# A change to a kernel

A Trainium2 kernel in raw Bass. Each change is traced through the code before it is run; then its result is given, and at the end why.

## The inputs

From the reference program:

~~~python
D_MODEL = 1024
BATCH = 1
SEQ = 1024
DEPTH = 1
DEC_BATCH = 1
DEC_SEQ = 256
PAST_LEN = 128
N_META = 16
HEAD_DIM = 64
N_HEADS = 8
N_KV_HEADS = 2
Q_PER_KV = N_HEADS // N_KV_HEADS
ATTN_W = N_HEADS * HEAD_DIM
KV_W = N_KV_HEADS * HEAD_DIM
REC_W = D_MODEL // 2
REC_BLOCKS = 8
REC_BW = REC_W // REC_BLOCKS
MIX_W = ATTN_W + REC_W
IN_COLS = ATTN_W + 2 * KV_W + 2 * REC_W
CONV_W = 4
CONV_LEFT = 2
RG_C = 8.0
WINDOW = 128
ATTN_BLK = 128
ROT_DIM = HEAD_DIM // 4
ROPE_THETA = 500000.0
N_GROUPS = 4
EXP_PER_GROUP = 8
N_EXPERTS = N_GROUPS * EXP_PER_GROUP
TOP_K = 2
D_EXPERT = D_MODEL // 2
MOE_BLK = 256
EPS = 1e-6
kernel_name = 'hymba_rglru_swa_hier_moe_encoder'
~~~

The reference program's inputs, by name, type and shape:

~~~text
x_prompt: float32 [1, 1024, 1024]
x_sample: float32 [1, 256, 1024]
meta_tokens: float32 [16, 1024]
ln_mix_g: float32 [1, 1024]
w_in: float32 [1, 1024, 1792]
conv_w: float32 [1, 4, 512]
conv_b: float32 [1, 512]
w_rgate_fwd: float32 [1, 8, 64, 64]
b_rgate_fwd: float32 [1, 512]
w_igate_fwd: float32 [1, 8, 64, 64]
b_igate_fwd: float32 [1, 512]
lam_fwd: float32 [1, 512]
w_rgate_bwd: float32 [1, 8, 64, 64]
b_rgate_bwd: float32 [1, 512]
w_igate_bwd: float32 [1, 8, 64, 64]
b_igate_bwd: float32 [1, 512]
lam_bwd: float32 [1, 512]
attn_sink: float32 [1, 8]
g_attn_out: float32 [1, 512]
g_rec_out: float32 [1, 512]
w_out: float32 [1, 1024, 1024]
ln_ffn_g: float32 [1, 1024]
w_router_grp: float32 [1, 1024, 4]
b_router_grp: float32 [1, 4]
w_router_exp: float32 [1, 1024, 32]
b_router_exp: float32 [1, 32]
w_exp_gate: float32 [1, 32, 1024, 512]
w_exp_up: float32 [1, 32, 1024, 512]
w_exp_down: float32 [1, 32, 512, 1024]
ln_final_g: float32 [1024]
~~~

## The kernel

This version passes the check below. Parts that the changes do not touch are left out, as marked.

~~~python
import math
from contextlib import ExitStack
import numpy as np
import concourse.bass as bass
from concourse import mybir
F32 = mybir.dt.float32
F32R = mybir.dt.float32r
I32 = mybir.dt.int32
U32 = mybir.dt.uint32
ALU = mybir.AluOpType
ACT = mybir.ActivationFunctionType
AX = mybir.AxisListType
P = 128
D = 1024
META = 16
SEQS = (1024, 256)
REAL = sum(SEQS)
NB = REAL // P
COLS = META + REAL
KD = D // P
HEADS = 8
# ... lines 22 to 24 left out
FT = REC // P
FTILES = 14
NCH = 3
CH = COLS // NCH
BANK = 512
EXP = 32
# ... lines 31 to 35 left out
RING = 2
# ... lines 37 to 40 left out
XRW = 2 + T0 + 1 + 2 + T1 + 1
RW = XRW - 3
# ... lines 43 to 51 left out
def done(t):
    return t + 1 + RING
# ... lines 54 to 57 left out
        self.nc, self.at, self.next, self.end = nc, at, start, start + size
    def take(self, name, shape, dt=F32):
        tensor = self.nc.alloc_sbuf_tensor_at(name, shape, dt, offset=self.next)
        self.at[name] = self.next
        self.next += -(-4 * math.prod(shape[1:]) // 32) * 32
        assert self.next <= self.end, name
        return tensor
def encoder(nc, a, out):
    top = ExitStack()
    with top:
        def sem(name):
            return top.enter_context(nc.semaphore(name))
# ... lines 70 to 77 left out
        def keep(name, shape, dt=F32):
            return top.enter_context(nc.sbuf_tensor(name, shape, dt))
        counts = keep("counts", [P, EXP])
        iota_e = keep("iota_e", [P, EXP])
        ident = keep("ident", [P, P])
        eps_t = keep("eps_t", [P, 1])
        with ExitStack() as mixer:
            at = {}
            def mk(name, shape, dt=F32):
                at[name] = -(-nc.sbuf_base // 32) * 32
                return mixer.enter_context(nc.sbuf_tensor(name, shape, dt))
            mk.at = at
            feat = mk("feat", [P, 2 * FT, COLS])
            k_pre = mk("k_pre", [P, COLS])
            v_tok = mk("v_tok", [P, (NB + 2) * P])
            v_small = mk("v_small", [META, P])
            ps = mixer.enter_context(nc.psum_tensor("ps", [P, 8, BANK], F32))
            block = mixer.enter_context(nc.Block())
            early, cleared_later = ExitStack(), []
            def early_sem(name):
                cleared_later.append(early.enter_context(nc.semaphore(name)))
                return cleared_later[-1]
            projected = project(nc, early_sem, sem, block, mk, ps, a, feat, k_pre, v_tok, v_small, ident, eps_t, iota_e, list_dram, h2_dram,
                                late_dram, k_dram)
            yg, q_pre = feat[:, 0:FT, :], feat[:, FT:2 * FT, :]
            rec = yg[:, :, META:COLS]
            planned = plan_tensors(nc, at, sem, block, projected)
            table, table_in = planned["table"], planned["table_in"]
            recycled = sem("recycled")
            last = mix(nc, mixer, sem, block, at, ps, a, projected, cleared_later, recycled, q_pre, rec, k_dram, v_tok, v_small, ident, eps_t, iota_e,
                       counts, h2_dram, u_dram, list_dram)
            early.close()
            make_table, store_table = plan(nc, sem, planned, counts, table_dram)
            experts(nc, mixer, sem, block, at, ps, a, last, ident, eps_t, table, table_in, make_table, store_table, recycled, list_dram, u_dram, h2_dram, late_dram, out)
# ... lines 112 to 118 stand in the diff
    w_raw = [sb(f"w_raw{s}", [P, KD, P]) for s in range(RING)]
    w_hi = [sb(f"w_hi{s}", [P, KD, P], F32R) for s in range(RING)]
    w_lo = [sb(f"w_lo{s}", [P, KD, P], F32R) for s in range(RING)]
    r_g = sb("r_g", [P, RW])
    i_g = sb("i_g", [P, RW])
    t_g = sb("t_g", [P, RW])
    a_g = sb("a_g", [P, RW])
    h_g = sb("h_g", [P, RW])
    xn = [r_g[:, 0:D], i_g[:, 0:D]]
# ... lines 128 to 134 stand in the diff
    k_hi = nc.alloc_sbuf_tensor_at("k_hi", [P, COLS], F32R, offset=mk.at["r_g"])
    k_lo = nc.alloc_sbuf_tensor_at("k_lo", [P, COLS], F32R, offset=mk.at["i_g"])
    vecs = sb("vecs", [P, FT, 11])
# ... lines 138 to 140 left out
    ssq = [sb(f"ssq{s}", [P, 1]) for s in range(RING)]
    rms = [sb(f"rms{s}", [P, 1]) for s in range(RING)]
    rstd = [sb(f"rstd{s}", [P, 1]) for s in range(RING)]
    tr = [ps[:, 0:2, :], ps[:, 2:4, :]]
    ps_r, ps_i = ps[:, 2:5, :], ps[:, 5:8, :]
# ... lines 146 to 150 left out
    x_arrived = [sem(f"x_arrived{s}") for s in range(RING)]
    w_arrived = [sem(f"w_arrived{s}") for s in range(RING)]
# ... lines 153 to 163 left out
    w_lo_done = sem("w_lo_done")
    proj_done = sem("proj_done")
    proj_out = sem("proj_out")
# ... lines 167 to 170 left out
    conv_done = sem("conv_done")
# ... lines 172 to 182 left out
    gelu_done = sem("gelu_done")
# ... lines 184 to 189 left out
    k_summed = sem("k_summed")
    k_hi_done = sem("k_hi_done")
    k_lo_done = sem("k_lo_done")
    k_stored = lasting_sem("k_stored")
    v_turned = sem("v_turned")
    v_out = sem("v_out")
# ... lines 196 to 204 left out
    def one(tensor, j, lo, hi):
        return tensor[:, bass.ds(j, 1), lo:hi].rearrange("p o c -> p (o c)")
    def vec(ft, j):
        return one(vecs, ft, j, j + 1)
    @block.sync
    def _(sp):
        sp.dma_start(ident[:, :], a["ident"]).then_inc(consts_in, 16)
# ... lines 212 to 223 left out
        sp.dma_start(h2_dram[REAL:ROWS, :], zeros).then_inc(fill_dma, 16)
        with sp.Fori(0, 4) as i:
            load_x(2 * i + 2, 0)
            load_x(2 * i + 3, 1)
        load_x(NB, 0)
        def load_w(f, s):
# ... lines 230 to 236 stand in the diff
            sp.dma_start(late_dram[b * P:(b + 1) * P, :], zeros).then_inc(fill_dma, 16)
        def load_gates(k):
            sp.wait_ge(gates_done, 4 * k + 1)
            sp.dma_start(gates[:, :, :], a["gates"][bass.ds(k, 1), :, :, :].rearrange("o p g c -> p (o g) c")
# ... lines 241 to 249 stand in the diff
        pool.iota(iota_e[:, :], pattern=[[1, EXP]], base=0, channel_multiplier=0,
                  allow_small_or_imprecise_dtypes=True).then_inc(fills, 1)
        pool.memset(xr[:, :, :], 0.0).then_inc(xr_cleared, 1)
        pool.iota(spare, pattern=[[0, 2 * LINE]], base=REAL, channel_multiplier=1).then_inc(fills, 1)
        pool.wait_ge(xn_done, done(NB))
        pool.dma_start(k_cos, a["cos"]).then_inc(k_tables_in, 16)
        pool.wait_ge(x_turned, done(NB))
# ... lines 257 to 259 left out
        for at in (META, META + P + REAL):
            pool.dma_start(k_dram[:, :, :, at:at + P].bitcast(F32), zeros[:, 0:4 * P].rearrange("p (g h c) -> p g h c", g=2, h=2)
                           ).then_inc(k_stored, 16)
        pool.wait_ge(proj_out, 2 + 2 * NCH)
# ... lines 264 to 266 left out
        pool.wait_ge(v_turned, 1)
        for at in (0, (NB + 1) * P):
            pool.memset(v_tok[:, at:at + P], 0.0).then_inc(v_padded, 1)
        for part, (k, ready) in enumerate(((k_hi, k_hi_done), (k_lo, k_lo_done))):
            pool.wait_ge(ready, 1)
# ... lines 272 to 277 left out
    def _(act):
        act.sem_inc(h_hi_done, RING)
        act.sem_inc(w_hi_done, RING)
        act.sem_inc(proj_out, 2)
# ... lines 282 to 284 left out
        def norm(t, s, round_):
# ... lines 286 to 290 left out
            act.activation(rms[s][0:n, :], ssq[s][0:n, :], ACT.Sqrt, bias=eps_t[0:n, :], scale=1.0 / D).then_inc(rms_done, 1)
        def hi(t, s):
            n = rows(t)
            act.wait_ge(x_turned, done(t))
            act.activation(h_hi[:, :, bass.ds(col(t), n)],
                           tr[s].rearrange("p b (k c) -> p (b k) c", c=P)[:, :, 0:n], ACT.Copy).then_inc(h_hi_done, 1)
        def split_w(f, s, round_):
            act.wait_ge(w_arrived[s], 16 * (round_ + 1))
            if isinstance(f, int) and f == 2:
                act.wait_ge(proj_done, 2 * NCH + 2 * NCH - 1)
            else:
                act.wait_ge(proj_done, NCH * f + NCH)
            act.activation(w_hi[s][:, :, :], w_raw[s][:, :, :], ACT.Copy).then_inc(w_hi_done, 1)
        def evacuate(f, s, c, put):
            act.wait_ge(proj_done, NCH * f + c + 1 + 2 * NCH)
# ... lines 306 to 311 stand in the diff
            def put(bank, c):
                if c == 0:
                    piece(2 + OFF1, bank, 0, META)
                    return piece(2, bank, 0, CH)
                if c == 1:
                    return piece(2 + CH, bank, 0, CH)
                n = T0 - 2 * CH
                piece(2 + 2 * CH, bank, 0, n)
                return piece(2 + OFF1 + META, bank, n, CH - n)
            return put
# ... lines 322 to 325 left out
        split_w(0, 0, 0)
        split_w(1, 1, 0)
        with act.Fori(0, 4) as i:
# ... lines 329 to 338 left out
        for c in range(NCH):
            for f, dst in enumerate((k_pre, v_pre)):
                n = 2 * c + f
                act.wait_ge(proj_done, n + 1 + 2 * NCH)
# ... lines 343 to 375 stand in the diff
            act.activation(r_g[:, :], flat_r[:, 0:RW], ACT.Sigmoid, bias=vec(k, 5 + 2 * d)).then_inc(r_done, 1)
            act.wait_ge(gates_done, 2 * n + 3)
            act.wait_ge(scanned, n + 1)
            act.activation(i_g[:, :], flat_i[:, 0:RW], ACT.Sigmoid, bias=vec(k, 6 + 2 * d)).then_inc(i_done, 1)
            evacuate(f, d, 0, put)
            act.wait_ge(r_done, n + 2)
            if d == 0:
                act.wait_ge(summed, k + 1)
            act.activation(t_g[:, :], r_g[:, :], ACT.Tanh, scale=one(decay, k, d, d + 1)).then_inc(ta_done, 1)
            act.activation(a_g[:, :], r_g[:, :], ACT.Exp, scale=one(ndecay, k, d, d + 1)).then_inc(ta_done, 1)
            act.wait_ge(ta_done, 3 * n + 2)
            act.activation(r_g[:, :], a_g[:, :], ACT.Square).then_inc(ta_done, 1)
# ... lines 388 to 409 stand in the diff
        dve.wait_ge(s_done, n + 2)
        dve.tensor_tensor(i_g[:, :], i_g[:, :], r_g[:, :], ALU.mult).then_inc(u_done, 1)
    def scan(dve, k, d):
        n = 2 * k + d
        dve.wait_ge(u_done, n + 2)
        dve.wait_ge(a_cut, n + 1)
        if d == 0:
            dve.wait_ge(rec_done, 2 * k + 2)
            dve.tensor_tensor_scan(h_g[:, :], a_g[:, :], i_g[:, :], 0.0, ALU.mult, ALU.add).then_inc(scanned, 1)
        else:
            dve.tensor_tensor_scan(t_g[:, ::-1], a_g[:, ::-1], i_g[:, ::-1], 0.0, ALU.mult,
                                   ALU.add).then_inc(scanned, 1)
    def recurrent(dve, k):
        dve.wait_ge(scanned, 2 * k + 3)
        dve.tensor_tensor(h_g[:, :], h_g[:, :], t_g[:, :], ALU.add).then_inc(summed, 1)
        dve.wait_ge(summed, k + 2)
        dve.wait_ge(gelu_done, k + 1)
        for lo_, hi_, at in ((META, T0, META), (OFF1 + META, RW, T0)):
            dst = one(feat, k, at, at + hi_ - lo_)
            dve.tensor_tensor(dst, dst, h_g[:, lo_:hi_], ALU.mult).then_inc(rec_done, 1)
    @block.vector
    def _(dve):
        dve.memset(eps_t[:, :], EPS).then_inc(eps_set, 1)
        dve.sem_inc(xn_done, RING)
        dve.sem_inc(h_lo_done, RING)
        dve.sem_inc(w_lo_done, RING)
# ... lines 436 to 438 left out
        dve.sem_inc(conv_done, 1)
# ... lines 440 to 447 left out
        def lo(t, s):
            n = rows(t)
            dve.wait_ge(h_hi_done, done(t))
            dst = bass.ds(col(t), n)
            dve.tensor_tensor(h_lo[:, :, dst], tr[s].rearrange("p b (k c) -> p (b k) c", c=P)[:, :, 0:n],
                              h_hi[:, :, dst].bitcast(F32), ALU.subtract).then_inc(h_lo_done, 1)
        def split_w(f, s):
            dve.wait_ge(w_hi_done, done(f))
            dve.tensor_tensor(w_lo[s][:, :, :], w_raw[s][:, :, :], w_hi[s][:, :, :].bitcast(F32),
                              ALU.subtract).then_inc(w_lo_done, 1)
# ... lines 458 to 489 left out
        then(dve.scalar_tensor_tensor(out=sp_p, in0=sp_p, scalar=2.0, in1=sp_z, op0=ALU.mult, op1=ALU.mult))
        then(dve.tensor_tensor(sp_p, sp_p, lam_pos, ALU.add))
        then(dve.tensor_scalar(decay, sp_p, 8.0, None, ALU.mult))
# ... lines 493 to 499 stand in the diff
            for j in range(1, 4):
                dve.wait_ge(conv_step, 3 * ft + j)
                dve.scalar_tensor_tensor(out=conv if j < 3 else one(xr, ft, 0, RW), in0=src[j], scalar=vec(ft, j),
                                         in1=conv, op0=ALU.mult, op1=ALU.add).then_inc(conv_step if j < 3 else conv_done, 1)
        split_w(2, 0)
        split_w(3, 1)
        dve.wait_ge(k_tables_in, 32)
        dve.wait_ge(proj_out, 2 + 2 * NCH)
        dve.tensor_tensor(k_cos, k_pre[:, :], k_cos, ALU.mult).then_inc(k_cos_done, 1)
        dve.wait_ge(k_swapped, 16 * len(ROTATED))
        dve.tensor_tensor(k_sin, k_alt, k_sin, ALU.mult).then_inc(k_sin_done, 1)
# ... lines 511 to 529 stand in the diff
            dve.scalar_tensor_tensor(out=t_g[:, :], in0=r_g[:, :], scalar=1.0, in1=t_g[:, :],
# ... lines 531 to 546 stand in the diff
        pe.sem_inc(proj_done, 2 * NCH)
        pe.sem_inc(gates_done, 1)
        pe.wait_ge(consts_in, 32)
        def turn(t, s):
            n = rows(t)
            pe.wait_ge(xn_done, done(t))
            pe.wait_ge(h_lo_done, free(t))
            for k in range(KD):
                mm = pe.transpose(tr[s][:, k // 4, (k % 4) * P:(k % 4) * P + n], xn[s][0:n, k * P:(k + 1) * P],
                                  ident[0:n, 0:n])
            mm.then_inc(x_turned, 1)
        def third(s, c, bank, ks=range(KD)):
            cols = slice(c * CH, (c + 1) * CH)
            for k in ks:
                for n, (w, h) in enumerate(((w_hi, h_hi), (w_hi, h_lo), (w_lo, h_hi))):
                    mm = pe.matmul(ps[:, bank, 0:CH], w[s][:, k, :], h[:, k, cols],
                                   start=(k == 0 and n == 0), stop=(k == KD - 1 and n == 2))
            if ks[-1] == KD - 1:
                mm.then_inc(proj_done, 1)
        def tile(f, s):
            pe.wait_ge(w_lo_done, done(f))
            for c in range(NCH):
                pe.wait_ge(proj_out, NCH * f + c + 1)
                third(s, c, (NCH * s + c) % 2)
        def gate_products(k, d):
            pe.wait_ge(gates_in, 16 * k + 16)
            pe.wait_ge(conv_done, k + 2)
            for bank, g, read in ((ps_r, 2 * d, r_done), (ps_i, 2 * d + 1, i_done)):
                pe.wait_ge(read, 2 * k + d + 1)
                for c in range(3):
                    n = min(BANK, RW - c * BANK)
                    mm = pe.matmul(bank[:, c, 0:n], gates[:, g, :], one(xr, k, c * BANK, c * BANK + n),
# ... lines 579 to 583 left out
        for c in range(NCH):
            for f in range(2):
                for ks in (range(0, KD // 2), range(KD // 2, KD)):
                    if ahead <= NB:
                        turn(ahead, ahead % 2)
                        ahead += 1
                    pe.wait_ge(h_lo_done, done(LAST_ROWS[c]))
# ... lines 591 to 614 stand in the diff
    weights = Area(nc, at, at["h_hi"], at["w_lo1"] + KD * P * 4 - at["h_hi"])
    branches = Area(nc, at, at["xr"], FT * XRW * 4)
    scans = Area(nc, at, at["r_g"], at["h_g"] + RW * 4 - at["r_g"])
    rotated = Area(nc, at, at["k_pre"], COLS * 4)
    mask, cos, sin, k_win = [None] * RING, [None] * RING, [None] * RING, [None] * RING
# ... lines 620 to 657 left out
    assert branches.next <= at["xr"] + (FT - 1) * XRW * 4
    branches.next = -(-(at["xr"] + (FT - 1) * XRW * 4) // 32) * 32
    entry = [[branches.take(f"entry{j}{s}", [P, 2]) for s in range(RING)] for j in range(2)]
# ... lines 661 to 665 left out
    addr = [branches.take(f"addr{s}", [P, 2], I32) for s in range(RING)]
    rbias = branches.take("rbias_bc", [P, ROUT])
    token = branches.take("token", [P, NB], I32)
    group_of = branches.take("group_of", [P, EXP])
    branches.next = branches.end - 4 * ATTN * 2
    a_hi = branches.take("a_hi", [P, FT, P], F32R)
    a_lo = branches.take("a_lo", [P, FT, P], F32R)
    junk = nc.alloc_sbuf_tensor_at("junk", [P, ATTN], F32, offset=at["a_lo"])
    w_hi = weights.take("wo_hi", [P, KD, D], F32R)
    w_lo = weights.take("wo_lo", [P, KD, D], F32R)
# ... lines 676 to 687 stand in the diff
    meta_p = weights.take("meta_p", [P, P])
# ... lines 689 to 697 stand in the diff
    mask[1] = scans.take("mask1", [P, KEYS])
    cos[1] = scans.take("cos_q1", [P, P])
# ... lines 700 to 705 stand in the diff
    ps_y = [ps[:, 4 + s, :] for s in range(2)]
    ps_o = ps[:, 6, :]
    ps_x = ps[:, 7, :]
    waited = sem("m_waited")
    alt_cleared = sem("m_alt_cleared")
    k_meta_in = [sem(f"m_k_meta_in{s}") for s in range(RING)]
# ... lines 712 to 727 left out
    tables_in = [sem(f"m_tables_in{s}") for s in range(RING)]
    keys_in = [sem(f"m_keys_in{s}") for s in range(RING)]
    x_in = [sem(f"m_x_in{s}") for s in range(RING)]
# ... lines 731 to 733 left out
    q_cos_done = sem("m_q_cos_done")
# ... lines 735 to 737 left out
    q_lo_done = sem("m_q_lo_done")
# ... lines 739 to 777 left out
    listed = [sem(f"m_listed{s}") for s in range(RING)]
# ... lines 779 to 812 left out
    def _(sp):
        def tables(t, s):
            sp.dma_start(mask[s][:, :], a["masks"][bass.ds(t, 1), :, :].rearrange("o p c -> (o p) c")).then_inc(tables_in[s], 16)
            sp.dma_start(cos[s][:, :], a["cos"][:, bass.ds(META + t * P, P)]).then_inc(tables_in[s], 16)
            sp.dma_start(sin[s][:, :], a["sin"][:, bass.ds(META + t * P, P)]).then_inc(tables_in[s], 16)
        def load_x(t, s):
            sp.dma_start(xh[s][:, :], a["x"][bass.ds(t * P, P), :]).then_inc(x_in[s], 16)
        def swap_q(t):
            for own, other in ROTATED:
                sp.dma_start(q_alt[own:own + TURN, :].rearrange("p (h c) -> p h c", c=P),
                             q_pre[other:other + TURN, :, bass.ds(META + t * P, P)]).then_inc(q_swapped, 16)
        def load_wo(n):
            sp.dma_start(wo_raw[n % 4][:, :], a["w_out"][:, WO_ORDER[n], :]).then_inc(wo_in[n], 16)
        sp.wait_ge(*projected["k_cos_done"])
        sp.wait_ge(*projected["k_swapped"])
        tables(0, 0)
        sp.wait_ge(alt_cleared, 1)
# ... lines 830 to 840 stand in the diff
            g = h // 4
            sp.dma_start(v_meta[h * META:(h + 1) * META, h * HD:(h + 1) * HD],
                         v_small[:, g * HD:(g + 1) * HD]).then_inc(v_meta_in, 16)
        sp.wait_ge(*projected["rec_done"])
# ... lines 845 to 847 left out
        def attn(t, s):
            if isinstance(t, int) and t == 0:
# ... lines 850 to 852 left out
                for n in range(4, KD):
                    sp.wait_ge(wo_lo_done, n - 3)
                    load_wo(n)
# ... lines 856 to 860 left out
                sp.dma_start(g_ffn[:, :], a["ln_ffn_g"][0].partition_broadcast(P)).then_inc(g_ffn_in, 16)
# ... lines 862 to 872 left out
        def outer(b, s):
            if isinstance(b, int) and b == NB - 1:
                sp.wait_ge(y_read, 4 * b + 6)
                sp.dma_start(h2_dram[b * P:b * P + P, :], xh[s][:, :]).then_inc(h2_out, 16)
                sp.wait_ge(u_done, b + 1)
            else:
                sp.wait_ge(u_done, b + 1)
                sp.dma_start(h2_dram[bass.ds(b * P, P), :], xh[s][:, :]).then_inc(h2_out, 16)
            sp.dma_start(u_dram[bass.ds(b * P, P), :], u[:, :]).then_inc(u_out, 16)
        def step(t, b1, b2, s):
# ... lines 883 to 893 left out
            elif b1 is not None:
# ... lines 895 to 898 left out
                for one in cleared_later:
                    sp.sem_clear(one)
# ... lines 901 to 909 left out
    def _(pool):
        def keys(s, dst, src, done):
            for g in range(2):
                pool.dma_start(k_win[s][g][:, :, dst], k_dram[:, g, :, src]).then_inc(done, 16)
# ... lines 914 to 918 left out
        pool.wait_ge(*projected["xr_dead"])
        pool.wait_ge(*projected["gates_dead"])
        pool.memset(q_alt[:, :], 0.0).then_inc(alt_cleared, 1)
        pool.wait_ge(*projected["k_stored"])
        window(0, 0)
        keys(0, slice(WIN, KEYS), slice(0, META), k_meta_in[0])
        pool.wait_ge(*projected["proj_done"])
        pool.memset(v_meta[:, :], 0.0).then_inc(v_meta_cleared, 1)
        pool.wait_ge(*projected["rec_done"])
# ... lines 928 to 934 left out
        def attn(t, s):
# ... lines 936 to 940 left out
            pool.tensor_copy(meta_p[:, :].rearrange("p (h m) -> p h m", m=META), probs[:, :, WIN:KEYS]).then_inc(meta_packed, 1)
# ... lines 942 to 960 left out
    def _(pe):
        pe.sem_inc(av_done, 1)
        pe.sem_inc(logits_done, 1)
        def scores(t, s, heads):
            if heads[0] == 0:
                pe.wait_ge(q_lo_done, t + 2)
                if isinstance(t, int) and t == 0:
                    pe.wait_ge(projected["proj_out"], projected["PUT"])
# ... lines 969 to 985 left out
        def turn_meta(t):
# ... lines 987 to 991 left out
            pe.transpose(ps_o[:, 0:P], meta_p[:, :], ident[:, :]).then_inc(meta_turned, 1)
        def times_v(t):
            if isinstance(t, int) and t == 0:
                pe.wait_ge(v_meta_in, 16 * HEADS)
                pe.wait_ge(*projected["v_out"])
                pe.wait_ge(*projected["v_padded"])
# ... lines 998 to 1000 left out
            for h in range(HEADS):
                pe.wait_ge(pt_out, HEADS * t + h + 3)
                for j in range(3):
                    last = h == HEADS - 1 and j == 2
# ... lines 1005 to 1048 left out
        def place(b):
            pe.wait_ge(route_step, ROUTE_STEPS * b + AT_HOT)
            pe.matmul(ps_x[:, 0:EXP], before[:, :], hot[:, :], start=True, stop=True)
            pe.matmul(ps_x[:, EXP:2 * EXP], ones[:, :], hot[:, :], start=True, stop=True).then_inc(ranked, 1)
        def step(t, b1, b2, s):
# ... lines 1054 to 1061 left out
            last = t is None and b1 is None
# ... lines 1063 to 1096 left out
    def _(act):
# ... lines 1098 to 1104 left out
        def sink_and_rec(t):
# ... lines 1106 to 1110 left out
            act.activation(r_hi[:, :, :], rec[:, :, bass.ds(t * P, P)], ACT.Copy).then_inc(r_hi_done, 1)
            act.activation(r_sq, rec[:, :, bass.ds(t * P, P)], ACT.Square).then_inc(r_sq_done, 1)
        def probs_out(t, heads):
            for h in heads:
# ... lines 1115 to 1117 left out
                act.activation(probs_t[:, h, :], ps_t[h % 2][:, 0:WIN], ACT.Copy).then_inc(pt_out, 1)
        def meta_copy(t):
# ... lines 1120 to 1122 left out
            act.activation(ssq_r[:, :], ps_o[:, P:P + 1], ACT.Copy).then_inc(ssq_r_out, 1)
            act.activation(meta_t[:, :], ps_o[:, 0:P], ACT.Copy).then_inc(meta_out, 1)
# ... lines 1125 to 1154 left out
        def wo_split(ns):
            for n in ns:
                act.wait_ge(wo_in[n], 16)
                act.activation(w_hi[:, WO_ORDER[n], :], wo_raw[n % 4][:, :], ACT.Copy,
                               scale=g_out[:, WO_ORDER[n]:WO_ORDER[n] + 1]).then_inc(wo_hi_done, 1)
        def attn_split(b):
            act.wait_ge(y_done, 4 * b) if not isinstance(b, int) or b > 0 else None
            act.wait_ge(ao_turned, b + 1)
            act.activation(a_hi[:, :, :], ps_t[0][:, :].rearrange("p (k c) -> p k c", c=P), ACT.Copy).then_inc(a_hi_done, 1)
        def h2_rms(b, s):
# ... lines 1165 to 1170 left out
            act.activation(u[:, :], xh[s][:, :], ACT.Square, accum_out=ssq_h[:, :]).then_inc(ssq_h_done, 1)
            act.wait_ge(ssq_h_done, b + 1)
            act.wait_ge(rstd_h_done, b) if not isinstance(b, int) or b > 0 else None
            act.activation(rms_h[:, :], ssq_h[:, :], ACT.Sqrt, bias=eps_t[:, :], scale=1.0 / D).then_inc(rms_h_done, 1)
        def step(t, b1, b2, s):
            last = t is None and b1 is None
# ... lines 1177 to 1186 left out
            if last:
# ... lines 1188 to 1193 left out
                route(b2)
            if t is not None:
                probs_out(t, range(4, HEADS))
# ... lines 1197 to 1202 stand in the diff
                    wo_split(range(4, KD))
        act.sem_inc(u_t_out, 2)
        act.sem_inc(pt_out, 2)
# ... lines 1206 to 1212 stand in the diff
        dve.sem_inc(a_lo_done, 2)
        dve.sem_inc(scaled, 2)
        dve.sem_inc(place_step, PLACE0)
        dve.sem_inc(ao_done, 1)
        dve.sem_inc(q_lo_done, 1)
# ... lines 1218 to 1223 stand in the diff
                              cos[s][:, :].unsqueeze(1).to_broadcast([P, 4, P]), ALU.mult).then_inc(q_cos_done, 1)
            dve.wait_ge(q_swapped, 16 * len(ROTATED) * (t + 1))
            dve.wait_ge(r_sum_done, t) if not isinstance(t, int) or t > 0 else None
# ... lines 1227 to 1231 left out
        def rec_split(t):
            dve.wait_ge(r_hi_done, t + 1)
            dve.tensor_tensor(r_lo[:, :, :], rec[:, :, bass.ds(t * P, P)], r_hi[:, :, :].bitcast(F32),
                              ALU.subtract).then_inc(r_lo_done, 1)
# ... lines 1236 to 1244 left out
        def wo_split(ns):
            for n in ns:
                k = WO_ORDER[n]
                dve.wait_ge(wo_hi_done, n + 1)
                dve.scalar_tensor_tensor(out=w_lo[:, k, :], in0=wo_raw[n % 4][:, :], scalar=g_out[:, k:k + 1],
                                         in1=w_hi[:, k, :].bitcast(F32), op0=ALU.mult, op1=ALU.subtract).then_inc(wo_lo_done, 1)
# ... lines 1251 to 1323 left out
        def attn_split(b):
            dve.wait_ge(a_hi_done, b + 1)
            dve.wait_ge(y_done, 4 * b) if not isinstance(b, int) or b > 0 else None
            dve.tensor_tensor(a_lo[:, :, :], ps_t[0][:, :].rearrange("p (k c) -> p k c", c=P), a_hi[:, :, :].bitcast(F32),
                              ALU.subtract).then_inc(a_lo_done, 1)
# ... lines 1329 to 1390 left out
        def step(t, b1, b2, s):
# ... lines 1392 to 1399 left out
                rec_rstd(b1)
                residual(b1, 1 - s, 0, 0)
            if t is not None:
# ... lines 1403 to 1409 stand in the diff
            if b2 is not None:
                route(b2)
            if t is not None:
# ... lines 1413 to 1418 left out
                gates_of(b2, s)
                place(b2, s)
            if t is None and b1 is None:
# ... lines 1422 to 1427 stand in the diff
            if t is not None and has_next(t):
                split_q(t + 1)
            if isinstance(t, int) and t == 0:
                wo_split(range(4, KD))
# ... lines 1432 to 1440 stand in the diff
                              logits_done=logits_done, u_t_out=u_t_out)
PLAN_STEPS = 17
EARLY = 4
def plan_tensors(nc, at, sem, block, projected):
    gates = Area(nc, at, at["gates"], 4 * P * 4)
    t = dict(table=gates.take("table", [1, MAXBLK * FIELDS], I32), ones=gates.take("p_ones", [P, EXP]),
             n_col=gates.take("n_col", [P, 1]), blocks_i=gates.take("blocks_i", [P, EXP], I32))
    for name in ("blocks", "block_end", "before_n", "weighed"):
        t[name] = gates.take(name, [P, EXP])
    for name in ("n_experts", "n_blocks", "offset", "real"):
# ... lines 1451 to 1456 left out
    def _(pool):
        pool.wait_ge(projected["gates_dead"][0], 1 + 4 * FT)
# ... lines 1459 to 1502 left out
def experts(nc, ctx, sem, block, at, ps, a, last, ident, eps_t, table, table_in, make_table, store_table, recycled, list_dram, u_dram, h2_dram, late_dram, out):
# ... lines 1504 to 1506 left out
    def sb(name, shape, dt=F32):
        return ctx.enter_context(nc.sbuf_tensor(name, shape, dt))
    def over(name, shape, offset, dt=F32):
        return nc.alloc_sbuf_tensor_at(name, shape, dt, offset=offset)
# ... lines 1511 to 1589 left out
        at = FIELDS * n + c
# ... lines 1591 to 1597 left out
    def _(sp):
# ... lines 1599 to 1633 left out
        last = field(sp, most + 1, 0, EXP - 1)
# ... lines 1635 to 1651 left out
    def _(pool):
        def copy_list(m, dst, done):
            if isinstance(m, int) and m == 0:
                pool.tensor_copy(dst[:, :], lists[:, 0, :]).then_inc(done, 1)
# ... lines 1656 to 1703 left out
        for ix, rows, done in ((ix_a, z_a, a_in), (ix_b, z_b, b_in)):
# ... lines 1705 to 1723 left out
    def _(pe):
# ... lines 1725 to 1765 left out
        def down(m, ready, need, his, los):
            pe.wait_ge(h_lo_done, m + 2)
            pe.wait_ge(y_out, m + 1)
            for c in range(2):
                pe.wait_ge(ready, need + c)
                for k in range(KDN):
                    for i in range(2):
                        cols = slice(k * D + i * BANK, k * D + (i + 1) * BANK)
# ... lines 1774 to 1797 left out
    def _(act):
        def split(m, kind):
            raw, hi, arrived, hi_done, used = kind[0], kind[1], kind[3], kind[4], kind[6]
            for c in range(2):
# ... lines 1802 to 1804 left out
                act.activation(hi[c][:, :], raw[c][:, :], ACT.Copy).then_inc(hi_done, 1)
# ... lines 1806 to 1815 left out
        def x_split(m):
            act.wait_ge(x_turned, m + 1)
            act.activation(x_hi[:, :, :], ps_x[:, :, :].rearrange("p b (k c) -> p (b k) c", c=P), ACT.Copy).then_inc(x_hi_done, 1)
# ... lines 1819 to 1823 left out
        def hid_split(m):
            act.wait_ge(hid_turned, m + 1)
            act.activation(h_hi[:, :, :], ps_h[:, :].rearrange("p (k c) -> p k c", c=P), ACT.Copy).then_inc(h_hi_done, 1)
# ... lines 1827 to 1841 left out
        act.activation(x_hi[:, 0:KG, :], ps_x[:, 0, :].rearrange("p (k c) -> p k c", c=P), ACT.Copy).then_inc(x0_hi_done, 1)
        act.wait_ge(x_turned, 1)
        act.activation(x_hi[:, KG:KD, :], ps_x[:, 1, :].rearrange("p (k c) -> p k c", c=P), ACT.Copy).then_inc(x_hi_done, 1)
# ... lines 1845 to 1859 left out
        def root(b):
            act.wait_ge(squared, b + 1)
            act.activation(rms[:, b:b + 1], ssq[:, b:b + 1], ACT.Sqrt, bias=eps_t[:, :], scale=1.0 / D).then_inc(rms_done, 1)
# ... lines 1863 to 1871 left out
        for c in range(2):
            act.wait_ge(d_arrived[c], 16 * most + 32)
            act.wait_ge(g_used, 2 * most + 4)
            act.activation(g_hi[c][:, :], raw_d[c][:, :], ACT.Copy).then_inc(l_hi_done, 1)
# ... lines 1876 to 1886 left out
    def _(dve):
        def split(m, kind):
            raw, hi, lo, hi_done, lo_done = kind[0], kind[1], kind[2], kind[4], kind[5]
            for c in range(2):
                dve.wait_ge(hi_done, 2 * m + c + 1)
                dve.tensor_tensor(lo[c][:, :], raw[c][:, :], hi[c][:, :].bitcast(F32), ALU.subtract).then_inc(lo_done, 1)
# ... lines 1893 to 1902 left out
        def x_split(m):
            dve.wait_ge(x_hi_done, m + 1)
            dve.tensor_tensor(x_lo[:, :, :], ps_x[:, :, :].rearrange("p b (k c) -> p (b k) c", c=P),
                              x_hi[:, :, :].bitcast(F32), ALU.subtract).then_inc(x_lo_done, 1)
# ... lines 1907 to 1912 left out
        def hid_split(m):
            dve.wait_ge(h_hi_done, m + 1)
            dve.tensor_tensor(h_lo[:, :, :], ps_h[:, :].rearrange("p (k c) -> p k c", c=P), h_hi[:, :, :].bitcast(F32),
                              ALU.subtract).then_inc(h_lo_done, 1)
# ... lines 1917 to 1920 left out
        dve.tensor_tensor(x_lo[:, 0:KG, :], ps_x[:, 0, :].rearrange("p (k c) -> p k c", c=P), x_hi[:, 0:KG, :].bitcast(F32),
                          ALU.subtract).then_inc(x0_lo_done, 1)
        dve.wait_ge(x_hi_done, 1)
        dve.tensor_tensor(x_lo[:, KG:KD, :], ps_x[:, 1, :].rearrange("p (k c) -> p k c", c=P), x_hi[:, KG:KD, :].bitcast(F32),
                          ALU.subtract).then_inc(x_lo_done, 1)
# ... lines 1926 to 1940 left out
        def last_down(c):
            dve.wait_ge(l_hi_done, c + 1)
            dve.tensor_tensor(g_lo[c][:, :], raw_d[c][:, :], g_hi[c][:, :].bitcast(F32), ALU.subtract).then_inc(l_lo_done, 1)
# ... lines 1944 to 1974 left out
def layouts(i):
    f = np.float32
    def feature_tiles(w):
# ... lines 1978 to 1984 stand in the diff
    gates = np.zeros((FT, P, 4, P), f)
    for g, name in enumerate(("w_rgate_fwd", "w_igate_fwd", "w_rgate_bwd", "w_igate_bwd")):
        for ft in range(FT):
            gates[ft, 0:HD, g, 0:HD] = i[name][0, 2 * ft]
            gates[ft, HD:P, g, HD:P] = i[name][0, 2 * ft + 1]
    vecs = [i["conv_w"][0, j] for j in range(4)] + [i["conv_b"][0]]
    vecs += [i[n][0] for n in ("b_rgate_fwd", "b_igate_fwd", "b_rgate_bwd", "b_igate_bwd", "lam_fwd", "lam_bwd")]
    router = np.zeros((D, ROUT), f)
# ... lines 1993 to 1997 left out
    pos = np.r_[np.arange(META + SEQS[0]), META + np.arange(SEQS[1])].astype(f)
# ... lines 1999 to 2008 left out
    last = (SEQS[0] // P - 1, NB - 1)
# ... lines 2010 to 2013 left out
    before = (np.arange(P)[:, None] < np.arange(P)[None, :]).astype(f)
# ... lines 2015 to 2049 left out
~~~

## The check

Each version is built for the chip and then run in the instruction-level simulator with its race detector on. The run must end, and the outputs must be finite and agree with the reference within bounds. A version can fail by a data race, a semaphore race, a deadlock, NaN or inf, wrong values, a read of memory that it has not written, or a refusal by the build. The simulator fills memory that was never written with NaN and refuses most reads of bytes that still belong to an earlier tile.

## Change 1, to the kernel above

~~~diff
--- before.py
+++ after.py
@@ -112,7 +112,6 @@
 def project(nc, sem, lasting_sem, block, mk, ps, a, feat, k_pre, v_tok, v_small, ident, eps_t, iota_e, list_dram, h2_dram, late_dram, k_dram):
     sb = mk
     X0 = 2
-    XT = X0 + FT
     xr = sb("xr", [P, FT, XRW])
     h_hi = sb("h_hi", [P, KD, COLS], F32R)
     h_lo = sb("h_lo", [P, KD, COLS], F32R)
@@ -128,7 +127,7 @@
     x_in = [t_g[:, 0:D], h_g[:, 0:D]]
     zeros = a_g[:, 0:D]
     spare = feat[:, 0, 0:2 * LINE].bitcast(I32)
-    conv = h_g[:, :]
+    conv = feat[:, 2 * FT - 2:2 * FT, :].rearrange("p t c -> p (t c)")[:, 0:RW]
     g_bc = feat[:, 1, 0:D]
     v_pre = v_tok[:, 0:COLS]
     k_alt, k_sin, k_cos = r_g[:, 0:COLS], i_g[:, 0:COLS], t_g[:, 0:COLS]
@@ -230,7 +229,7 @@
             sp.wait_ge(w_lo_done, free(f))
             sp.dma_start(w_raw[s][:, :, :], a["w_in"][bass.ds(f, 1), :, :, :].rearrange("o p k c -> p (o k) c")
                          ).then_inc(w_arrived[s], 16)
-        with sp.Fori(0, XT // 2) as i:
+        with sp.Fori(0, 2) as i:
             load_w(2 * i + 2, 0)
             load_w(2 * i + 3, 1)
         for b in range(ROWS // P):
@@ -241,9 +240,11 @@
                          ).then_inc(gates_in, 16)
         with sp.Fori(0, FT - 1) as k:
             load_gates(k)
-            load_w(2 * k + XT + 2, 0)
-            load_w(2 * k + XT + 3, 1)
+            load_w(2 * k + 6, 0)
+            load_w(2 * k + 7, 1)
         load_gates(FT - 1)
+        load_w(FTILES - 2, 0)
+        load_w(FTILES - 1, 1)
     @block.gpsimd
     def _(pool):
         pool.memset(zeros, 0.0).then_inc(fills, 1)
@@ -306,6 +307,8 @@
             put(ps[:, (NCH * s + c) % 2, :], c).then_inc(proj_out, 1)
         def put_flat(dst):
             return lambda bank, c: act.activation(dst(c), bank[:, 0:CH], ACT.Copy)
+        def put_feat(j):
+            return put_flat(lambda c: one(feat, j, c * CH, (c + 1) * CH))
         def put_xr(ft):
             def piece(dst, bank, lo, n):
                 return act.activation(one(xr, ft, dst, dst + n), bank[:, lo:lo + n], ACT.Copy)
@@ -343,33 +346,28 @@
                 act.activation(dst[:, c * CH:(c + 1) * CH], ps[:, FIRST_BANKS[c][f], 0:CH], ACT.Copy).then_inc(proj_out, 1)
                 if n >= 2 * NCH - 2:
                     split_w(f + 2, f, 1)
-        for ft in range(FT):
-            f = X0 + ft
-            for c in range(NCH):
-                evacuate(f, f % 2, c, put_xr(ft))
-            if ft < FT - 1:
-                split_w(f + 2, f % 2, f // 2 + 1)
-            if ft == 0:
+        for c in range(NCH):
+            evacuate(X0, 0, c, put_xr(0))
+            if c == 0:
                 act.wait_ge(k_summed, 1)
                 act.wait_ge(k_sin_done, 1)
                 act.activation(k_hi[:, :], k_cos, ACT.Copy).then_inc(k_hi_done, 1)
-                act.wait_ge(v_turned, 1)
-                act.activation(v_tok[:, P:(NB + 1) * P], ps[:, 2:5, :].rearrange("p b c -> p (b c)")[:, 0:REAL], ACT.Copy
-                               ).then_inc(v_out, 1)
-                act.activation(v_small[:, :], ps[0:META, 5, 0:P], ACT.Copy).then_inc(v_out, 1)
+        split_w(X0 + 2, 0, 2)
+        act.wait_ge(v_turned, 1)
+        act.activation(v_tok[:, P:(NB + 1) * P], ps[:, 2:5, :].rearrange("p b c -> p (b c)")[:, 0:REAL], ACT.Copy
+                       ).then_inc(v_out, 1)
+        act.activation(v_small[:, :], ps[0:META, 5, 0:P], ACT.Copy).then_inc(v_out, 1)
+        for c in range(NCH):
+            evacuate(X0 + 1, 1, c, put_feat(0))
         act.wait_ge(lam_step, LAM_STEPS)
         act.wait_ge(fill_dma, 32 + 16 * ROWS // P)
         act.wait_ge(k_stored, K_STORES)
         def gelu(k):
-            act.wait_ge(proj_out, NCH * (XT + k + 1) + 2)
+            act.wait_ge(proj_out, NCH * (2 * k + 4) + 2)
             act.activation(one(feat, k, 0, COLS), one(feat, k, 0, COLS), ACT.Gelu_apprx_tanh).then_inc(gelu_done, 1)
-        def put_feat(k, d):
-            return put_flat(lambda c: one(feat, 2 * k + d, c * CH, (c + 1) * CH))
-        def recur(k, d, last=False):
-            n, f = 2 * k + d, 2 * k + XT + d
-            put = put_feat(k, d)
-            if not last:
-                split_w(f + 1, 1 - d, k + XT // 2 + d)
+        def recur(k, d, put):
+            n, f = 2 * k + d, 2 * k + X0 + 2 + d
+            split_w(f + 1, 1 - d, k + 2 + d)
             act.wait_ge(gates_done, 2 * n + 2)
             act.wait_ge(u_done, n + 1)
             act.wait_ge(s_done, n + 1)
@@ -388,22 +386,24 @@
             evacuate(f, d, 1, put)
             act.wait_ge(v_done, n + 1)
             act.activation(r_g[:, :], t_g[:, :], ACT.Sqrt).then_inc(s_done, 1)
-            if last:
-                return
             if d == 1:
                 gelu(k)
             evacuate(f, d, 2, put)
         with act.Fori(0, FT - 1) as k:
-            recur(k, 0)
-            recur(k, 1)
-        recur(FT - 1, 0)
-        recur(FT - 1, 1, last=True)
+            recur(k, 0, put_xr(k + 1))
+            recur(k, 1, put_feat(k + 1))
+        recur(FT - 1, 0, put_feat(FT))
+        recur(FT - 1, 1, put_feat(FT + 1))
+        split_w(FTILES - 1, 1, FTILES // 2 - 1)
+        act.wait_ge(conv_done, FT + 1)
+        for c in range(NCH):
+            evacuate(FTILES - 2, 0, c, put_feat(2 * FT - 2))
+        for c in range(NCH - 1):
+            evacuate(FTILES - 1, 1, c, put_feat(2 * FT - 1))
     def last_outputs(act):
         f = FTILES - 1
         act.wait_ge(proj_done, NCH * f + 3 + 2 * NCH)
         act.activation(feat[:, 2 * FT - 1, 2 * CH:3 * CH], ps[:, (NCH + 2) % 2, 0:CH], ACT.Copy).then_inc(proj_out, 1)
-        act.wait_ge(proj_out, NCH * (XT + FT) + 2)
-        act.activation(feat[:, FT - 1, :], feat[:, FT - 1, :], ACT.Gelu_apprx_tanh).then_inc(gelu_done, 1)
     def drive(dve, k, d):
         n = 2 * k + d
         dve.wait_ge(ix_done, n + 1)
@@ -493,7 +493,7 @@
         then(dve.tensor_scalar(ndecay, sp_p, -8.0, None, ALU.mult))
         assert step[0] == LAM_STEPS
         def convolve(ft):
-            dve.wait_ge(proj_out, NCH * (X0 + ft) + NCH + 2)
+            dve.wait_ge(proj_out, NCH * (X0 + 2 * ft) + NCH + 2)
             dve.wait_ge(conv_done, ft + 1)
             src = [one(xr, ft, j, j + RW) for j in range(4)]
             dve.tensor_scalar(conv, src[0], vec(ft, 0), vec(ft, 4), ALU.mult, ALU.add).then_inc(conv_step, 1)
@@ -511,19 +511,14 @@
         dve.wait_ge(k_sin_done, 1)
         dve.wait_ge(k_cos_done, 1)
         dve.tensor_tensor(k_cos, k_cos, k_sin, ALU.add).then_inc(k_summed, 1)
-        for ft in range(FT):
-            if ft < FT - 1:
-                split_w(X0 + ft + 2, ft % 2)
-            if ft == 0:
-                dve.wait_ge(k_summed, 1)
-                dve.wait_ge(k_hi_done, 1)
-                dve.tensor_tensor(k_lo[:, :], k_cos, k_hi[:, :].bitcast(F32), ALU.subtract).then_inc(k_lo_done, 1)
-            convolve(ft)
-        dve.wait_ge(conv_done, FT + 1)
-        def decayed(k, d, last=False):
-            n, f = 2 * k + d, 2 * k + XT + d
-            if not last:
-                split_w(f + 1, 1 - d)
+        dve.wait_ge(k_summed, 1)
+        dve.wait_ge(k_hi_done, 1)
+        dve.tensor_tensor(k_lo[:, :], k_cos, k_hi[:, :].bitcast(F32), ALU.subtract).then_inc(k_lo_done, 1)
+        convolve(0)
+        split_w(X0 + 2, 0)
+        def decayed(k, d):
+            n = 2 * k + d
+            dve.wait_ge(conv_done, k + 2)
             dve.wait_ge(i_done, n + 2)
             dve.tensor_tensor(i_g[:, :], i_g[:, :], one(xr, k, 0, RW), ALU.mult).then_inc(ix_done, 1)
             dve.wait_ge(ta_done, 3 * n + 3)
@@ -531,16 +526,21 @@
                                      op0=ALU.add, op1=ALU.mult).then_inc(v_done, 1)
             cut = OFF1 if d == 0 else T0 - 1
             dve.memset(a_g[:, cut:cut + 1], 0.0).then_inc(a_cut, 1)
+        def rec_step(k, d):
+            split_w(2 * k + X0 + 3 + d, 1 - d)
+            if d == 1 and not (isinstance(k, int) and k == FT - 1):
+                convolve(k + 1)
+            decayed(k, d)
+            drive(dve, k, d)
+            scan(dve, k, d)
         with dve.Fori(0, FT - 1) as k:
-            for d in range(2):
-                decayed(k, d)
-                drive(dve, k, d)
-                scan(dve, k, d)
+            rec_step(k, 0)
+            rec_step(k, 1)
             recurrent(dve, k)
-        decayed(FT - 1, 0)
-        drive(dve, FT - 1, 0)
-        scan(dve, FT - 1, 0)
-        decayed(FT - 1, 1, last=True)
+        rec_step(FT - 1, 0)
+        rec_step(FT - 1, 1)
+        recurrent(dve, FT - 1)
+        split_w(FTILES - 1, 1)
     @block.tensor
     def _(pe):
         pe.sem_inc(x_turned, RING)
@@ -591,24 +591,24 @@
                     pe.wait_ge(w_lo_done, done(f))
                     third(f, c, FIRST_BANKS[c][f], ks)
         assert ahead == NB + 1
-        for f in range(X0, XT):
-            tile(f, f % 2)
-            if f == X0:
-                pe.wait_ge(proj_out, 2 + 2 * NCH)
-                for b in range(NB):
-                    pe.transpose(ps[:, 2 + b // 4, (b % 4) * P:(b % 4 + 1) * P],
-                                 v_pre[:, META + b * P:META + (b + 1) * P], ident[:, :])
-                pe.transpose(ps[0:META, 5, 0:P], v_pre[:, 0:META], ident[:, :]).then_inc(v_turned, 1)
+        tile(X0, 0)
+        pe.wait_ge(proj_out, 2 + 2 * NCH)
+        for b in range(NB):
+            pe.transpose(ps[:, 2 + b // 4, (b % 4) * P:(b % 4 + 1) * P],
+                         v_pre[:, META + b * P:META + (b + 1) * P], ident[:, :])
+        pe.transpose(ps[0:META, 5, 0:P], v_pre[:, 0:META], ident[:, :]).then_inc(v_turned, 1)
+        tile(X0 + 1, 1)
         pe.wait_ge(v_out, 2)
         with pe.Fori(0, FT) as k:
             for d in range(2):
                 gate_products(k, d)
-                tile(2 * k + XT + d, d)
+                tile(2 * k + X0 + 2 + d, d)
+        tile(FTILES - 2, 0)
+        tile(FTILES - 1, 1)
     return dict(proj_done=(proj_done, TILES_DONE), proj_out=proj_out, PUT=2 + NCH * FTILES, xr_dead=(ix_done, 2 * (FT - 1)),
                 gates_dead=(gates_done, 1 + 4 * (FT - 1)), rec_done=(rec_done, 2 + 2 * FT), k_stored=(k_stored, K_STORES),
                 k_cos_done=(k_cos_done, 1), k_swapped=(k_swapped, 16 * len(ROTATED)), v_out=(v_out, 2), v_padded=(v_padded, 2),
-                last_outputs=last_outputs, drive=lambda dve: drive(dve, FT - 1, 1),
-                finish=lambda dve: (scan(dve, FT - 1, 1), recurrent(dve, FT - 1)))
+                w_split=(w_lo_done, done(FTILES - 2)), last_outputs=last_outputs)
 LAM_STEPS = 27
 def mix(nc, ctx, sem, block, at, ps, a, projected, cleared_later, recycled, q_pre, rec, k_dram, v_tok, v_small, ident, eps_t, iota_e, counts,
         h2_dram, u_dram, list_dram):
@@ -676,12 +676,15 @@
     probs = weights.take("probs", [P, HEADS, KEYS])
     v_meta = weights.take("v_meta", [P, ATTN])
     attn_o = weights.take("attn_o", [P, ATTN])
+    weights.next = at["w_raw0"]
+    xh = [weights.take(f"xh{s}", [P, D]) for s in range(RING)]
+    g_ffn = weights.take("g_ffn", [P, D])
     r_hi = weights.take("rec_hi", [P, FT, P], F32R)
     r_lo = weights.take("rec_lo", [P, FT, P], F32R)
-    wo_raw = [nc.alloc_sbuf_tensor_at(f"wo_raw{k}", [P, D], F32, offset=weights.next + k * D * 4) for k in range(4)]
-    xh = [weights.take(f"xh{s}", [P, D]) for s in range(RING)]
-    g_ffn = weights.take("g_ffn", [P, D])
     u = weights.take("u", [P, D])
+    wo_raw = [nc.alloc_sbuf_tensor_at(f"wo_raw{k}", [P, D], F32, offset=at[name])
+              for k, name in enumerate(("w_raw0", "w_raw1", "w_hi0", "w_lo0"))]
+    assert (at["xh0"], at["xh1"], at["g_ffn"], at["u"]) == (at["w_raw0"], at["w_raw1"], at["w_hi0"], at["w_lo0"])
     router = weights.take("router", [P, KD, ROUT])
     before = weights.take("before_sb", [P, P])
     ones = weights.take("ones_m", [P, P])
@@ -689,9 +692,7 @@
     meta_t = weights.take("meta_t", [P, P])
     logits = weights.take("logits", [P, ROUT])
     mlog = weights.take("mlog", [P, EXP])
-    hot = weights.take("hot", [P, EXP])
     base = weights.take("base", [P, EXP])
-    prod = weights.take("prod", [P, 2, EXP])
     hots = weights.take("hots", [P, 2, EXP])
     probs_t = scans.take("probs_t", [P, HEADS, WIN])
     k_win[1] = [scans.take(f"k_win1{g}", [P, 2, KEYS], F32R) for g in range(2)]
@@ -700,6 +701,8 @@
     sin[1] = scans.take("sin_q1", [P, P])
     u_t = scans.take("u_t", [P, KD, P])
     r_sum = scans.take("rec_sum", [P, P])
+    hot = scans.take("hot", [P, EXP])
+    prod = scans.take("prod", [P, 2, EXP])
     r_sq = q_sin[:, :].rearrange("p (k c) -> p k c", c=P)
     ps_sc = [ps[:, s, :] for s in range(2)]
     ps_t = [ps[:, 2 + s, :] for s in range(2)]
@@ -830,11 +833,17 @@
         sp.dma_start(sink[:, :], a["sink"][0].partition_broadcast(P)).then_inc(sink_in, 16)
         sp.dma_start(g_out[:, :], a["g_out"]).then_inc(g_out_in, 16)
         sp.dma_start(g_col[:, :], a["ffn_col"]).then_inc(consts_in, 16)
+        ready, count = projected["w_split"]
+        sp.wait_ge(ready, count)
+        load_wo(0)
+        sp.wait_ge(ready, count + 1)
+        load_wo(1)
+        sp.wait_ge(projected["proj_done"][0], projected["proj_done"][1] - NCH)
+        load_wo(2)
+        load_wo(3)
         sp.wait_ge(projected["proj_out"], projected["PUT"] - 2)
         swap_q(0)
         sp.wait_ge(*projected["proj_done"])
-        for n in range(4):
-            load_wo(n)
         sp.wait_ge(v_meta_cleared, 1)
         sp.wait_ge(*projected["v_out"])
         for h in range(HEADS):
@@ -1197,6 +1206,8 @@
                 meta_copy(t)
                 if b1 is not None:
                     h2_rms(b1, 1 - s)
+                if isinstance(t, int) and t == 0:
+                    wo_split(range(2, 4))
                 if has_next(t):
                     q_split(t + 1)
                 if isinstance(t, int) and t == 0:
@@ -1206,7 +1217,8 @@
         q_split(0)
         projected["last_outputs"](act)
         act.wait_ge(g_out_in, 16)
-        wo_split(range(0, 4))
+        act.wait_ge(*projected["proj_done"])
+        wo_split(range(0, 2))
         run(act, step)
     @block.vector
     def _(dve):
@@ -1218,6 +1230,8 @@
         dve.sem_inc(den_done, 1)
         dve.sem_inc(y_read, 2)
         def rope_q(t, s):
+            if isinstance(t, int) and t == 0:
+                dve.wait_ge(projected["proj_out"], projected["PUT"] - 2)
             dve.wait_ge(tables_in[s], tables_of(t, s))
             dve.wait_ge(q_lo_done, t + 1)
             dve.tensor_tensor(q_cos[:, :].rearrange("p (h c) -> p h c", c=P), q_pre[:, :, bass.ds(META + t * P, P)],
@@ -1403,7 +1417,7 @@
                 softmax_max(t, s, range(4, 8))
                 sink_diff(t)
                 if isinstance(t, int) and t == 0:
-                    wo_split(range(0, 4))
+                    wo_split(range(0, 2))
             if b1 is not None:
                 residual(b1, 1 - s, 0, 1)
                 attn_rstd(b1)
@@ -1422,6 +1436,8 @@
                 ffn_scale(b2, s)
             if t is not None and has_next(t):
                 rope_q(t + 1, 1 - s)
+            if isinstance(t, int) and t == 0:
+                wo_split(range(2, 4))
             if b1 is not None and t is not None:
                 ffn_root(b1)
                 ffn_scale(b1, 1 - s)
@@ -1432,9 +1448,7 @@
                 dve.wait_ge(consts_in, 64)
                 scale_router()
         rope_q(0, 0)
-        projected["drive"](dve)
         split_q(0)
-        projected["finish"](dve)
         dve.wait_ge(sink_in, 16)
         run(dve, step)
     return raws, raw_in, dict(y_done=y_done, y_read=y_read, u_out=u_out, u_done=u_done, h2_out=h2_out, listed=listed, r_lo_done=r_lo_done,
@@ -1978,7 +1992,7 @@
         w = w.reshape(KD, P, -1)
         q = [np.r_[h * HD:(h + 1) * HD, (h + 4) * HD:(h + 5) * HD] for h in range(4)]
         k, v, *rec = (np.arange(c, c + P) for c in range(ATTN, w.shape[2], P))
-        cols = [k, v, *rec, *q]
+        cols = [k, v, *(rec[j * FT + ft] for ft in range(FT) for j in range(2)), *q]
         return np.stack([w[:, :, c].transpose(1, 0, 2) for c in cols])
     def per_feature(v):
         return v.reshape(FT, P).T
~~~

### Trace

1. Hunks in order.
- `XT` is removed.
- `conv` moves from `h_g` to the flattened `feat[:, 6:8, :]`, columns 0:1315.
- The SP weight loads become f 2..5, then 6..11 in the gate loop, then 12 and 13.
- ACT gains `put_feat(j)`. Tile 2 goes to `xr[0]` and tile 3 to `feat[0]`, both before the loop, and `recur` takes a `put`.
- `gelu` waits on a new count, and `last_outputs` loses its gelu.
- DVE runs `convolve` inside the recurrence, with new split order.
- PE runs tiles 2 and 3, then 4..11 beside the gates, then 12 and 13.
- In `mix`, `xh`, `g_ffn`, `u` and `wo_raw` are pinned on w_raw0, w_raw1, w_hi0 and w_lo0. `hot` and `prod` move to scans.
- wo loads 0..3 are issued earlier, and `wo_split(0..4)` is cut into 0..2 and 2..4.
- `rope_q(0)` gains a proj_out wait, and `cols` is interleaved.

2. Tile numbering. `cols` gives k, v, then rec[ft], rec[4+ft] for ft 0..3, then q. So f=2+2ft is the x branch and f=3+2ft the gelu branch, with q at f 10..13.
ACT: `recur(0,0)` has f=4 and `put_xr(1)`; `recur(0,1)` has f=5 and `put_feat(1)`; `recur(2,1)` has f=9 and `put_feat(3)`; `recur(3,0)` has f=10 to feat 4; `recur(3,1)` has f=11 to feat 5. Tiles 12 and 13 go to feat 6 and 7. Values land where `yg` and `q_pre` expect them.

3. Weight rounds. `split_w(f+1, 1-d, k+2+d)`: k=0,d=0 is f=5, round 2; k=0,d=1 is f=6, round 3; k=3,d=1 is f=12, round 6; tile 13 is round 6. Each equals f//2. The DVE splits are 4, then 2k+5+d = 5..12, then 13, so w_lo_done ends at 2+14=16. `tile(4)` needs 4+1+2=7, which split 4 gives. SP loads each of 2..13 once, and all agree.

4. Does the new interleaving block in `project`? `convolve(0)` needs proj_out 3*2+5=11, which tile 2's third chunk makes (2+6+3). `gate_products(0,0)` needs conv_done 2, met. `tile(4)` chunk 2 needs proj_out 15, made by chunk 0 of f=4 in `recur(0,0)`.
In `rec_step(0,1)`, split 6 needs ACT's split 6, which needs proj_done 21, the end of tile 4. `convolve(1)` needs proj_out 17, made at the end of `recur(0,0)`, which depends only on DVE's `rec_step(0,0)`. `gate_products(1,0)` needs conv_done 3. At k=3 no convolve follows. `gelu(0)` needs 14 and `gelu(3)` needs 32, the latter made when f=9 is out in `recur(2,1)`. SP's `load_gates(1)` follows `load_w(7)`, which needs split 5 in `rec_step(0,0)`. No cycle appears here.

5. Banks. Tiles use (3s+c)%2, so banks 0 and 1. Gates and the v transposes use 2..7. `pe.wait_ge(v_out, 2)` still precedes the gate products. No PSUM conflict is added.

6. New home of `conv`: 1315 columns cover feat[6] and 19 columns of feat[7]. The first q write there is tile 12, after `act.wait_ge(conv_done, FT + 1)`, which is 5 with the seed of 1. Each `tensor_scalar` waits conv_done ft+1. The access is contiguous SBUF, so it is legal and ordered.

7. The new early writer of `feat[0]`. The kernel has `spare = feat[:, 0, 0:2 * LINE].bitcast(I32)`. Pool fills it with `pool.iota(spare, ... base=REAL ...)`; only a DMA that fills `list_dram` can use that value inside `project`.
The ACT wait that collects the fills is `act.wait_ge(fill_dma, 32 + 16 * ROWS // P)`. The late_dram loop accounts for 16*ROWS/P, h2_dram for 16, and the remaining 16 fits the list fill from `spare`. The DMA line itself is left out.
Formerly the first write to feat[0] was `put_feat(0,0)` in `recur(0,0)`, after this wait. Now `evacuate(X0 + 1, 1, c, put_feat(0))` stands above it.

8. Does another edge close it? `evacuate(3, ...)` waits proj_done 3*3+c+1+6 = 16..18 from PE. Tile 3 waits w_lo_done and proj_out; these lead to `w_arrived`, `xn_done`, `k_summed` and `v_turned`. None of the printed ones waits on `fill_dma`.
The list DMA may be issued by SP ahead of the weight loads. The Trainium skill, page DMA: Bandwidth & Descriptors, says completion is not FIFO per issuing engine and that only the full semaphore count, not a partial one, shows a DMA done. On that reading, a later weight load arriving is not counted here as proof of the read of `spare`. ACT's write of columns 0:432 of feat[0] and the DMA's read of the same bytes are unordered on the printed lines.

9. Other old users of reused memory. `g_bc` in feat[1] was needed only for the norms; `put_feat(1)` comes in `recur(0,1)`, after proj_done far past all `xn`. `zeros` is a_g, first overwritten in `recur` after the fill and k_stored waits. k_lo in i_g and k_cos in t_g are also behind `k_stored`. Only feat[0] slipped ahead of its guard.

10. Space in `mix`, with KEYS 400 and WIN 384. wo_hi and wo_lo take 65536, probs 12800, v_meta and attn_o 4096: 82432, below w_raw0 at 82944. Six 4096-byte slots follow, and xh0, xh1, g_ffn, (r_hi, r_lo), u match the assertion. The tail in w_lo1 is 1280+512+512+512+512+160+128+128+256 = 4000 of 4096, taking ROUT as 40.
Scans: 12288+6400+1600+1024+4096+512+384 = 26304, against 4*5280+5260 = 26380. Both fit, the second by 76 bytes.

11. Early wo loads. wo 0 into w_raw0 waits w_lo_done 15, after split 12; wo 1 waits 16, after split 13. wo 2 and 3 go into w_hi0 and w_lo0 after proj_done 45, when tile 12 is finished. ACT's split into wo_hi waits for all of proj_done. `rope_q(0)` waits PUT-2 = 42, chunk 0 of tile 13, and reads columns 16..143, inside chunk 0. These hold.

12. Could the later wo splits hang? SP's `for n in range(4, KD)` waits wo_lo_done n-3, so n=6 needs 3, now made on DVE after `rope_q(1)`, which needs SP's `swap_q(1)`. Whether that swap is issued before the loop is in left-out lines 850 to 852 or 856 to 872. `g_ffn` shares wo_raw[2], so its load must follow split 6, already behind `rope_q(1)` in the old order. The swap therefore came before line 861, but perhaps not before the loop. This stays open.

13. Weighing. Numbering, counts, space and most reuse close. The open hang rests on unseen lines. The finding met first is in step 8: ACT's tile 3 output overwrites `spare` with no wait on `fill_dma` in between. The forecast is a data race on feat[0]. What could save it is an unseen wait on the list fill before the tile 3 evacuation.

Verdict before the run: it fails with a data race (chance of passing: 33 in 100).

### Result

The version passed the check. It also gave the right result on a Trainium2 chip.

## Why change 1 passed

A near version failed with a data race:

~~~text
RaceCondition: Single-core race (core 0)
READ(feat) without proper synchronization with prior op WRITE(feat) which is Activation instruction #148, but this READ is only synchronized with Activation instructions through #147.
Prior Instruction I-643 : ACT Activation wait:S[proj_done]>=43 out=[dt.float32@feat_set+7776:[[10368, 128], [1, 432]]] in=[dt.float32@ps_set:[[4096, 128], [1, 432]], 0, 1, 0] func=ActivationFunctionType.Copy  update:S[proj_out]++1
[cut]
~~~

From that version to this one:

~~~diff
--- before.py
+++ after.py
@@ -1231,4 +1231,6 @@
         dve.sem_inc(y_read, 2)
         def rope_q(t, s):
+            if isinstance(t, int) and t == 0:
+                dve.wait_ge(projected["proj_out"], projected["PUT"] - 2)
             dve.wait_ge(tables_in[s], tables_of(t, s))
             dve.wait_ge(q_lo_done, t + 1)
~~~

The change moves tiles 12 and 13, the last two q tiles, behind the recurrence. ACT now issues `evacuate(FTILES - 2, 0, c, put_feat(2 * FT - 2))` after its copy for `split_w(FTILES - 1, 1, ...)`. DVE's last work before `rope_q(0, 0)` is its own `split_w(FTILES - 1, 1)`, which follows only that ACT copy.

`rope_q(0, 0)` reads columns 16 to 143 of all four q tiles, so it needs chunk 0 of tiles 12 and 13. `dve.wait_ge(projected["proj_out"], projected["PUT"] - 2)` waits for 2 + 42 - 2 = 42. The seed of 2, 39 chunks of tiles 0 to 12 and chunk 0 of tile 13 make exactly 42.

The near version lacks only this wait. Its message names a write at offset 7776 = 6 * 1296 behind `proj_done` 43 = 3 * 12 + 1 + 6: tile 12, chunk 0. The reader is likely the first multiply in `rope_q(0, 0)`; it is ordered only through ACT #147, likely the copy for tile 13's weights.

The old kernel had no such wait, but `decayed(FT - 1, 1, last=True)` waited for `ta_done`, whose increments ACT issued after evacuating chunk 0 of tile 13.

The rule, from the message, is that a cross-engine read needs a wait covering the write. The pass on the chip is reported.

The trace in hindsight. Step 8 went wrong. It took `evacuate(X0 + 1, 1, c, put_feat(0))`, placed above `act.wait_ge(fill_dma, 32 + 16 * ROWS // P)`, as an unordered overwrite of `spare`. It assumed that no earlier wait covers the DMA that reads `spare`, though that DMA is not printed. Its own last step admitted that such a wait could exist. The passing run reported no race there. The printed code could not settle that suspicion, so it supported an open question and not a finding.

Step 11 did visit the real danger: `rope_q(0)` waits for 42 and reads inside chunk 0. That closure is right, but it omitted what the wait replaced, the `ta_done` wait in the removed `decayed(FT - 1, 1, last=True)`. Step 12's possible hang is absent from this version, since the run ended; its inference about the place of the swap stayed unproved. Step 10's conclusion that both areas fit holds.

To carry over. When a producer's last writes are moved behind the work that its consumer used to wait on, recount which write the consumer's latest wait covers, and check that the wait now stated reaches the last tile the first read touches.
